# A change to a kernel

A Trainium2 kernel in raw Bass. Each change is traced through the code before it is run; then its result is given, and at the end why.

## The inputs

From the reference program:

~~~python
D_MODEL = 1024
BATCH = 1
SEQ = 256
DEPTH = 1
CHUNK = 64
N_ATTN_HEADS = 8
HEAD_DIM = 64
ATTN_WIDTH = N_ATTN_HEADS * HEAD_DIM
CONV_GROUPS = 8
CONV_WIDTH_CH = 512
CONV_K = 3
Q_BLOCK = 128
FFN_HIDDEN = int(math.ceil(8 * D_MODEL / 3 / 256) * 256)
RMS_EPS = 1e-6
_COLS = [ATTN_WIDTH, ATTN_WIDTH, ATTN_WIDTH, N_ATTN_HEADS,
         CONV_WIDTH_CH, CONV_WIDTH_CH, CONV_WIDTH_CH,
         D_MODEL, D_MODEL]
IN_COLS = sum(_COLS)
_SPLITS = list(np.cumsum(_COLS)[:-1])
DEPTH_2 = 2
N_MIXERS = 2
N_HEADS = 8
HEAD_DIM_2 = D_MODEL // N_HEADS
DIFF_HALF = HEAD_DIM_2 // 2
MOBA_BLOCK = 256
MOBA_TOPK = 3
D_FF = -(-8 * D_MODEL // (3 * 256)) * 256
N_BUCKETS = 32
MAX_EXACT = N_BUCKETS // 2
MAX_DISTANCE = 2048
N_MOBA_LAYERS = (DEPTH_2 + 1) // 2
N_DIFF_LAYERS = DEPTH_2 // 2
NEG_INF = -1e30
_drawn_inputs = setup_inputs
def setup_inputs(seed=0):
    out = dict(first_inputs(seed))
    for name, value in second_inputs(seed + 1).items():
        if name != "x":
            out[name + "_2"] = value
    return out
def setup_inputs(seed=0):
    import zlib
    import numpy as np
    out = dict(_drawn_inputs(seed))
    spreads = {}
    factors = {'ada_b_2': 3.645}
    for name, (base, spread) in spreads.items():
        noise = np.random.default_rng([zlib.crc32(name.encode()), seed]).standard_normal(out[name].shape)
        drawn = base * np.exp(spread * noise) if base else spread * noise
        out[name] = __import__('jax').numpy.asarray(drawn.astype(out[name].dtype))
    for name, factor in factors.items():
        out[name] = (out[name] * factor).astype(out[name].dtype)
    return out
~~~

## The kernel

This version passes the check below. Parts that the changes do not touch are left out, as marked.

~~~python
import math
from contextlib import ExitStack
import concourse.bass as bass
from concourse import mybir
F32 = mybir.dt.float32
F32R = mybir.dt.float32r
ALU = mybir.AluOpType
ACT = mybir.ActivationFunctionType
AX_X = mybir.AxisListType.X
P = 128
S = 256
NT = S // P
D = 1024
KC = D // P
H = 8
HD1 = 64
AW = H * HD1
AC = AW // P
HD2 = D // H
DIFF = HD2 // 2
FF = -(-8 * D // (3 * 256)) * 256
FG = FF // 256
BUCKETS = 32
EPS = 1e-6
NEG = -1e30
LAMBDA_INIT = 0.8 - 0.6 * math.exp(-0.3 * 1)
SLAB = 2048
# ... lines 28 to 34 stand in the diff
MOD_GAIN = {(layer, part, what): N_MOD + KC * (4 * layer + 2 * part + (what == 2))
            for layer in range(2) for part in range(2) for what in (1, 2)}
IDENT, FLIP, TRI, ONES = 0, P, 2 * P, 3 * P
MASK = ONES + P
N_CONST = MASK + S
BIAS_W = 3 * P
GAIN_SLOT = {"mix": 0, "ffn": 1, (0, 0): 2, (0, 1): 0, (1, 0): 1, (1, 1): 2}
W0, W1 = slice(0, P), slice(P, 3 * P)
# ... lines 43 to 67 left out
def load_order():
# ... lines 69 to 71 left out
    after = {}
    for b, (lo, hi) in enumerate(plan):
        for k in range(KC):
            at = lo + k * (hi - lo) // (KC - 1) if b else (4 + k if k < 2 else 14 + 2 * (k - 2))
# ... lines 76 to 80 left out
STREAM = load_order()
SLOT = {m: i % N_RAW for i, (kind, m) in enumerate(STREAM) if kind == "main"}
def moving_order(blocks):
    first = [(0, i, c) for i, cs in enumerate(blocks) for c in cs]
# ... lines 85 to 87 left out
        self.sem, self.count, self.at = sem, 0, {}
    def up(self, *keys, by=1):
        self.count += by
        for key in keys:
            assert key not in self.at, key
            self.at[key] = self.count
        return self.sem, by
class Lane:
    def __init__(self, engine):
        self.engine, self.passed, self.next, self.slabs = engine, {}, 0, 0
    def wait_ge(self, signal, *keys):
        for key in keys:
            while key not in signal.at:
                yield
            value = signal.at[key]
            if self.passed.get(id(signal), 0) < value:
                self.passed[id(signal)] = value
                self.engine.wait_ge(signal.sem, value)
    def items(self, n):
        while self.slabs <= n and self.next < len(STREAM):
            i, (kind, m) = self.next, STREAM[self.next]
            self.next += 1
            self.slabs += kind == "main"
            yield i, kind, m
# ... lines 112 to 118 left out
def build_program(nc, dram, out):
    with ExitStack() as ctx:
        def sb(name, shape, dt=F32):
            return ctx.enter_context(nc.sbuf_tensor(name, shape, dt))
        signals = []
        def sig(name):
            signals.append(Signal(ctx.enter_context(nc.semaphore(name))))
            return signals[-1]
        with ExitStack() as arriving:
            raw = [arriving.enter_context(nc.sbuf_tensor(f"raw{i}", [P, SLAB], F32)) for i in range(N_RAW)]
        low = [sb(f"low{i}", [P, SLAB], F32R) for i in range(N_RAW)]
        high = [sb(f"high{i}", [P, SLAB], F32R) for i in range(N_HI)]
        x_res = sb("x_res", [P, NT, D])
        h_hi = sb("h_hi", [P, KC, S], F32R)
        h_lo = sb("h_lo", [P, KC, S], F32R)
# ... lines 134 to 136 left out
        work_v = sb("work_v", [P, NT, D])
        bias = sb("bias", [P, H, S])
        gain = [sb(f"gain{i}", [P, D]) for i in range(3)]
# ... lines 140 to 144 left out
        prob_t = [sb(f"prob_t{i}", [P, 3 * P]) for i in range(2)]
        const = sb("const", [P, N_CONST])
        cols = sb("cols", [P, N_COLUMNS])
        mod_cols = sb("mod_cols", [P, 8, KC])
        stat = sb("stat", [P, 32])
# ... lines 150 to 153 left out
        wf_raw = sb("wf_raw", [P, KC * H])
# ... lines 155 to 160 left out
        ident_r = sb("ident_r", [H, H], F32R)
        diff_stat = sb("diff_stat", [P, NT * H])
        minus_half = sb("minus_half", [P, NT * H])
        psum = [ctx.enter_context(nc.psum_tensor(f"psum{i}", [P, 512], F32)) for i in range(8)]
# ... lines 165 to 173 stand in the diff
        gain_in = [sig(f"gain_in{i}") for i in range(3)]
        stored = sig("stored")
        rounded, squared, affined, evacuated, hi_made, exped, probs_copied, small_act = (sig(n) for n in (
            "rounded", "squared", "affined", "evacuated", "hi_made", "exped", "probs_copied", "small_act"))
        rest, summed, modulated, joined, scaled, h_hi_made, h_lo_made, gained, x_made, produced, lo_made = (sig(n) for n in (
            "rest", "summed", "modulated", "joined", "scaled", "h_hi_made", "h_lo_made", "gained", "x_made", "produced", "lo_made"))
        squared_dve = sig("squared_dve")
# ... lines 181 to 187 stand in the diff
        flip = const[:, FLIP:FLIP + P]
        tri = const[:, TRI:ONES + P]
        mask = const[:, MASK:MASK + S]
        work_a = work[:, 0:NT * D]
        work_b = work[:, NT * D:].rearrange("p (k n) -> p k n", k=KC)
        heads = work[:, :].rearrange("p (h n) -> p h n", h=H)
        qT = work_b[:, 0:AC, :]
        kT = work_b[:, AC:2 * AC, :]
# ... lines 196 to 202 left out
        def col(name, a=0, n=None):
            o, w = COLUMNS[name]
            return cols[:, o + a:o + a + (w if n is None else n)]
        def half_of(t, c):
            return slice((2 * t + c) * 512, (2 * t + c + 1) * 512)
        def tile_of(t):
            return slice(t * P, (t + 1) * P)
        def pair(i):
            return psum[i][:, :].rearrange("p (k n) -> p k n", k=2)
        bank_of = {}
        owner = {i: [] for i in range(8)}
        turn = [0]
        def bank(key, *freed, at=None):
            if at is None:
                at = turn[0] % 4
                turn[0] += 1
            for signal, done in owner[at]:
                yield from pe.wait_ge(signal, done)
            owner[at] = list(freed)
# ... lines 222 to 229 stand in the diff
            at = 4 * layer + 2 * part
            return mod_cols[:, at, :], mod_cols[:, at + 1, :], [(modulated, (layer, part, 0)), (modulated, (layer, part, 1))]
        GROUPS = [[(0, 4), (4, 8)], [(0, 2), (2, 6), (6, 8)]]
        PIECES = [[[(0, 2), (2, 4)], [(4, 8)]], [[(0, 1), (1, 2)], [(2, 4), (4, 6)], [(6, 8)]]]
        ALL_PIECES = [[p for g in PIECES[t] for p in g] for t in range(NT)]
        def pe_turn(stage, t):
            for g, (a, b) in enumerate(GROUPS[t]):
# ... lines 237 to 243 stand in the diff
        def act_affine(stage, t, g):
            scale, shift, given = columns_of(stage)
            a, b = GROUPS[t][g]
            yield from act.wait_ge(turned, (stage, t, g))
            for signal, key in given:
                yield from act.wait_ge(signal, key)
            for k in range(a, b):
                o, to = psum[bank_of[stage, t, g]][:, (k - a) * P:(k - a + 1) * P], work_b[:, k, tile_of(t)]
                if shift is None:
                    m = nc.scalar.activation(to, o, ACT.Copy, scale=scale[:, k:k + 1])
# ... lines 254 to 266 stand in the diff
                *h_lo_made.up(*((stage, t, k) for k in range(a, b))))
        def act_square(src, key, t, c, base):
            nc.scalar.activation(work_v[:, t, c * 512:(c + 1) * 512], src, ACT.Square, scale=D ** -0.5,
# ... lines 270 to 276 stand in the diff
            yield from pool.wait_ge(signal, key)
            yield from pool.wait_ge(small_pool, "halves")
            nc.gpsimd.tensor_tensor(sums, sums, minus_half[:, 0:n], ALU.pow).then_inc(*powed.up(key))
        def dve_scale_x(stage, t):
            yield from dve.wait_ge(powed, ("x", stage, t))
            for c in range(2):
                nc.vector.tensor_scalar(work_a[:, half_of(t, c)], x_res[:, t, c * 512:(c + 1) * 512],
                                        stat[:, 2 * t:2 * t + 1], None, ALU.mult).then_inc(*scaled.up((stage, t, c)))
        POST = {0: ("out1", "mix"), 1: (("down", 0), "ffn"), 2: ("moba_o", (0, 0)), 3: (("down", 1), (0, 1)),
# ... lines 286 to 291 left out
        def act_post_norm(stage):
            tag, _ = POST[stage]
            for signal, key in FREE[stage]:
                yield from act.wait_ge(signal, key)
            def square_y(t, c):
                yield from act.wait_ge(slab, ("sum", tag, t, c))
# ... lines 298 to 316 left out
        def dve_gain(stage, t, c):
            slot = GAIN_SLOT[POST[stage][1]]
            yield from dve.wait_ge(squared, ("y", stage, t, c))
            nc.vector.tensor_tensor(work_a[:, half_of(t, c)], psum[4 + 2 * t + c][:, :],
                                    gain[slot][:, c * 512:(c + 1) * 512], ALU.mult).then_inc(*gained.up((stage, t, c)))
        def dve_post_norm(stage):
# ... lines 323 to 325 left out
            def make_x(t):
# ... lines 327 to 330 left out
                for c in range(2):
                    x = x_res[:, t, c * 512:(c + 1) * 512]
                    nc.vector.scalar_tensor_tensor(
                        out=x, in0=work_a[:, half_of(t, c)], scalar=stat[:, 4 + 2 * t:5 + 2 * t], in1=x,
                        op0=ALU.mult, op1=ALU.add).then_inc(*x_made.up((stage, t, c)))
# ... lines 336 to 357 left out
        def dve_modulation(layer, part, what):
# ... lines 359 to 363 left out
            if what == 0:
                nc.vector.tensor_tensor(place, o, b, ALU.add).then_inc(*modulated.up(key))
                return
            nc.vector.scalar_tensor_tensor(out=o, in0=o, scalar=2.0 - what, in1=b, op0=ALU.add, op1=ALU.add).then_inc(
# ... lines 368 to 370 left out
            nc.vector.tensor_tensor(place, o, mod_given[:, g:g + KC], ALU.mult).then_inc(*modulated.up(key))
        def pool_gain(layer, part, stage):
# ... lines 373 to 375 left out
            nc.gpsimd.dma_start(column, gain_col[:, n, :], allow_slow_non_contiguous=True).then_inc(*gain_out[n].up("column", by=16))
# ... lines 377 to 379 left out
            nc.gpsimd.dma_start(gain[slot][:, :], gain_dram[n].partition_broadcast(P)).then_inc(
                *gain_in[slot].up((layer, part), by=16))
        def sp_load(i):
            kind, m = STREAM[i]
            src = dram["ada"][m] if kind == "ada" else dram[MAIN[m][0]][MAIN[m][1]]
            if i >= N_RAW:
                before, b = STREAM[i - N_RAW]
# ... lines 387 to 397 stand in the diff
            nc.vector.tensor_tensor(low[i % N_RAW][:, s], raw[i % N_RAW][:, s], high[n % N_HI][:, s].bitcast(F32),
                                    ALU.subtract).then_inc(*rest.up(key))
        def dve_sum(i, m):
            raw_rows = raw[i % N_RAW][:, :].rearrange("p (a n) -> p a n", a=2)
            yield from dve.wait_ge(raw_in[i % N_RAW], i)
            yield from dve.wait_ge(small_act, "c")
            for a in range(2):
                w = raw_rows[:, a, :]
                last = nc.vector.tensor_tensor_reduce(
                    out=w, in0=w, in1=c_row[:, :], scale=1.0, scalar=0.0, op0=ALU.mult, op1=ALU.add,
                    accum_out=mod_raw[:, 2 * m + a:2 * m + a + 1])
            section, at = divmod(m, KC // 2)
# ... lines 410 to 436 left out
        h_tok = (lambda k, t: h_hi[:, k, tile_of(t)], lambda k, t: h_lo[:, k, tile_of(t)])
# ... lines 438 to 441 left out
        def pe_still(name, index, data, ready, freed, alias=(), kcs=KC, n_chunks=2):
            n = NUM[name, index]
            hi, lo = data
            yield from pe.wait_ge(rest, n)
            wh = high[n % N_HI][:, :].rearrange("p (k n) -> p k n", k=kcs)
            wl = low[SLOT[n]][:, :].rearrange("p (k n) -> p k n", k=kcs)
            for b, j0 in enumerate(range(0, n_chunks, 2)):
                o = yield from bank((name, index, b), *freed[b])
                for k in range(kcs):
                    for signal, key in ready(k):
                        yield from pe.wait_ge(signal, key)
                    for j in (j0, j0 + 1):
                        to = o[:, (j - j0) * S:(j - j0 + 1) * S]
                        a, r = wh[:, k, j * P:(j + 1) * P], wl[:, k, j * P:(j + 1) * P]
                        first, last = k == 0 and j == j0, k == kcs - 1
                        nc.tensor.matmul(to, a, hi(k), start=first, stop=False)
                        nc.tensor.matmul(to, a, lo(k), start=False, stop=False)
                        m = nc.tensor.matmul(to, r, hi(k), start=False, stop=last and j > j0)
            m.then_inc(*slab.up(n, (name, index), *alias))
        def pe_moving(name, parts, data, ready, kcs, k_all, freed, tag, between={}):
            hi, lo = data
            parts_n, seen = [NUM[name, p[0]] for p in parts], set()
            for t, i, c in moving_order([p[2] for p in parts]):
# ... lines 465 to 479 stand in the diff
                    vh, vl = wh[:, k, j * 512:(j + 1) * 512], wl[:, k, j * 512:(j + 1) * 512]
                    nc.tensor.matmul(psum[b][:, :], hi(k0 + k, t), vh, start=first, stop=False)
                    nc.tensor.matmul(psum[b][:, :], hi(k0 + k, t), vl, start=False, stop=False)
                    m = nc.tensor.matmul(psum[b][:, :], lo(k0 + k, t), vh, start=False, stop=last)
                done = t == NT - 1 and c == blocks[-1]
                final = k0 + kcs == k_all
                m.then_inc(*slab.up(*((n,) if done else ()), *((("sum", tag, t, c),) if final else ())))
                if (t, i, c) in between:
                    yield from between[t, i, c]()
        def freed_by_norm(stage):
            return lambda t, c: [(gained, (stage, t, c)), (squared, ("y", stage, t, c))]
        def freed_by_values(tag):
            return lambda t, c: [(evacuated, ("values", tag, t, c))]
# ... lines 493 to 495 left out
        def pe_wide(name, data, ready, stage, first={}, second={}):
# ... lines 497 to 500 left out
        def act_values(tag, c):
            for t in range(NT):
                yield from act.wait_ge(slab, ("sum", tag, t, c))
                nc.scalar.activation(work_v[:, t, c * 512:(c + 1) * 512], psum[4 + 2 * t + c][:, :], ACT.Copy).then_inc(
                    *evacuated.up(("values", tag, t, c)))
        FFN = [("gate_up1", "down1", 0, 0, 1), ("gate_up2", "down2", 0, 2, 3), ("gate_up2", "down2", 1, 4, 5)]
# ... lines 507 to 510 left out
        def pe_down(f, *groups, between={}):
            _, down, base, _, behind = FFN[f]
# ... lines 513 to 517 left out
        def pe_rows(f, t):
            gate_up, _, base, before, _ = FFN[f]
            o = yield from bank(("rows", f, t), (evacuated, ("silu row", f, t)), (produced, ("row", f, t)))
            for a in range(2):
                n = NUM[gate_up, base * 2 * FG + a * FG]
                yield from pe.wait_ge(rest, n)
# ... lines 524 to 526 left out
                for k in range(KC):
                    yield from pe.wait_ge(h_lo_made, (before, t, k))
# ... lines 529 to 556 left out
        def pe_ffn(f, meanwhile={}):
            gate_up, _, base, before, behind = FFN[f]
# ... lines 559 to 573 left out
        def act_ffn(f):
            gate_up, down, base, _, _ = FFN[f]
# ... lines 576 to 594 left out
        def dve_ffn(f, meanwhile={}):
            gate_up, down, base, _, _ = FFN[f]
# ... lines 597 to 667 left out
        def dve_biased(tag, h, i):
# ... lines 669 to 672 left out
            for t, w in enumerate((W0, W1)):
# ... lines 674 to 677 left out
                else:
                    m = nc.vector.tensor_tensor_reduce(
                        out=z[:, w], in0=o[:, w], in1=bias[:, h, P:S] if t == 0 else bias[:, h, :],
                        scale=1.0, scalar=-3e38, op0=ALU.add, op1=ALU.max, accum_out=s[:, 6 + t:7 + t])
# ... lines 682 to 732 left out
        def act_y_hi(tag, k, signal, done, src, scale=1.0):
# ... lines 734 to 737 left out
        def dve_y_lo(tag, k, src, scale=None):
# ... lines 739 to 747 left out
        def pe_attend1(n):
# ... lines 749 to 761 left out
            if n < H:
# ... lines 763 to 767 left out
                def minus_c(o, w):
                    row = ident_r[:, h:h + 1].to_broadcast([H, P])
# ... lines 770 to 845 left out
        def act_apply_pairs(*pairs):
            for h, _ in pairs:
                yield from act.wait_ge(produced, ("o", h))
                for a in range(2 * NT):
                    yield from act.wait_ge(squared, ("o", h, a - 1) if a else ("o", h - 2, 2 * NT - 1) if h else ("x", 3, 1, 1))
                    nc.scalar.activation(
                        lam_pr[:, :], heads[:, h + a // NT, tile_of(a % NT)], ACT.Square,
                        accum_out=diff_stat[:, NT * h + a:NT * h + a + 1]).then_inc(*squared.up(("o", h, a)))
        def dve_apply_pairs(*pairs):
            for h, _ in pairs:
                yield from dve.wait_ge(applied, ("diff", h))
                nc.vector.tensor_copy(heads[:, h:h + 2, 0:S], pair(bank_of["o", h])).then_inc(*produced.up(("o", h)))
                sums = diff_stat[:, NT * h:NT * h + 2 * NT]
                yield from dve.wait_ge(squared, ("o", h, 2 * NT - 1))
                nc.vector.tensor_scalar(sums, sums, 1.0 / HD2, EPS, ALU.mult, ALU.add).then_inc(*joined.up(("o", h)))
        def dve_scale_pairs(*pairs):
            for h0 in pairs:
                yield from dve.wait_ge(powed, ("o", h0))
                for h in (h0, h0 + 1):
# ... lines 865 to 867 left out
                    m.then_inc(*scaled.up(("o", h)))
        def pe_turn_pairs(*pairs):
            for h in (h for h0 in pairs for h in (h0, h0 + 1)):
                o = yield from bank(("rows", h), *y_bank("diff", h))
                yield from pe.wait_ge(scaled, ("o", h))
                for t in range(NT):
                    m = nc.tensor.transpose(o[:, tile_of(t)], heads[:, h, tile_of(t)], ident)
                m.then_inc(*turned.up(("rows", h)))
        def act_turn_pairs(*pairs):
            for h in (h for h0 in pairs for h in (h0, h0 + 1)):
                yield from act.wait_ge(turned, ("rows", h))
                yield from act_y_hi("diff", h, turned, ("rows", h), psum[bank_of["rows", h]][:, 0:S], subln_sc[:, 0:1])
        def dve_turn_pairs(*pairs):
            for h in (h for h0 in pairs for h in (h0, h0 + 1)):
                yield from dve.wait_ge(hi_made, ("diff", h))
                yield from dve_y_lo("diff", h, psum[bank_of["rows", h]][:, 0:S], subln_sc[:, 0:1])
# ... lines 884 to 899 stand in the diff
                for signal, key in ready(k):
                    yield from pe.wait_ge(signal, key)
                vh, vl = wf_hi[:, k * H:(k + 1) * H], wf_lo[:, k * H:(k + 1) * H]
                nc.tensor.matmul(o[0:H, 0:S], vh, h_hi[:, k, :], start=k == 0, stop=False)
                nc.tensor.matmul(o[0:H, 0:S], vh, h_lo[:, k, :], start=False, stop=False)
                m = nc.tensor.matmul(o[0:H, 0:S], vl, h_hi[:, k, :], start=False, stop=k == KC - 1)
            m.then_inc(*small_pe.up("logits"))
            yield from pe_moving("v1", [(1, KC // 2, (0,))], h_tok, ready, KC // 2, KC, freed_by_values("v1"), "v1")
# ... lines 908 to 910 left out
            m.then_inc(*small_pe.up("gates"))
# ... lines 912 to 916 left out
            yield from pe.wait_ge(small_dve, "logf")
            yield from pe.wait_ge(const_in, "const")
# ... lines 919 to 925 left out
            m.then_inc(*small_pe.up("sums"))
# ... lines 927 to 953 left out
            for tag, before, behind in (("moba", 1, 2), ("diff", 3, 4)):
                ready, v = h_ready(before), tag + "_v"
# ... lines 956 to 981 left out
                else:
# ... lines 983 to 986 left out
                    yield from pe_attend(tag, 9)
                    yield from pe_turn_pairs(0, 2)
                    yield from pe_apply_pairs((4, None), (6, None))
# ... lines 990 to 1012 stand in the diff
            yield from act.wait_ge(c_in, "c")
            nc.scalar.activation(c_row[:, :], c_row[:, :], ACT.Silu).then_inc(*small_act.up("c"))
            yield from act.wait_ge(small_dve, "u")
            nc.scalar.activation(a_f, u_f, ACT.Abs).then_inc(*small_act.up("abs"))
            yield from act.wait_ge(small_act, "abs")
            nc.scalar.activation(a_f, a_f, ACT.Exp, scale=-1.0).then_inc(*small_act.up("exp"))
            yield from act.wait_ge(small_dve, "one")
            nc.scalar.activation(l_f, a_f, ACT.Ln).then_inc(*small_act.up("ln"))
            yield from act.wait_ge(small_dve, "lambdas")
            nc.scalar.activation(lam_sb[:, 0:2], lam_sb[:, 0:2], ACT.Exp).then_inc(*small_act.up("lambdas"))
            def query(g):
                yield from act_next("qk1", g)
                yield from act.wait_ge(slab, ("qk1", g))
                yield from act.wait_ge(h_lo_made, ("in", 1, KC - 1))
                nc.scalar.activation(qT[:, 2 * g:2 * g + 2, :], pair(bank_of["qk1", g, 0]), ACT.Copy, scale=HD1 ** -0.5).then_inc(
# ... lines 1028 to 1030 left out
            yield from act.wait_ge(small_dve, "cq")
            nc.scalar.activation(ident_r[:, :], ident[0:H, 0:H], ACT.Copy)
            nc.scalar.activation(ck_hi[:, :], psum[bank_of["sums"]][0:H, S:2 * S], ACT.Copy).then_inc(*small_act.up("ck"))
# ... lines 1034 to 1037 left out
            for g in range(2):
                yield from act_next("mix", 2 + g)
                yield from act.wait_ge(slab, ("mix", 2 + g))
                nc.scalar.activation(zc[:, 2 * g:2 * g + 2, :], pair(bank_of["mix", 2 + g, 0]), ACT.Copy).then_inc(
# ... lines 1042 to 1045 left out
                for j in range(2 * g, 2 * g + 2):
                    yield from act.wait_ge(produced, ("z", g))
                    nc.scalar.activation(ya[:, j, :], zc[:, j, :], ACT.Copy, scale=col("conv", 3 * j + 2, 1)).then_inc(
                        *small_act.up(("tap", j)))
            for g in range(2):
                yield from act_next("mix", g)
                yield from act.wait_ge(produced, ("conv", g))
                nc.scalar.activation(y_hi[:, AC + 2 * g:AC + 2 * g + 2, :], ya[:, 2 * g:2 * g + 2, :], ACT.Copy).then_inc(
                    *hi_made.up(("conv", g)))
                yield from act_attend1(6 + g)
            for n, place in enumerate((gate_c, gate_a)):
                for g in range(4):
                    index = 6 + 4 * n + g
                    yield from act_next("mix", index)
                    yield from act.wait_ge(slab, ("mix", index))
                    yield from act.wait_ge(lo_made, ("conv", 1))
                    nc.scalar.activation(place[:, 2 * g:2 * g + 2, :], pair(bank_of["mix", index, 0]), ACT.Sigmoid).then_inc(
# ... lines 1063 to 1084 left out
            for tag, behind in (("moba", 2), ("diff", 4)):
# ... lines 1086 to 1088 left out
                for g in range(4):
                    for what, index, scale in (("q", g, Q_SCALE[tag]), ("k", 4 + g, 1.0)):
                        yield from act_next(tag + "_qk", index)
                        yield from act.wait_ge(slab, (tag + "_qk", index))
                        if g == 0 and what == "q":
                            yield from act.wait_ge(h_lo_made, (behind - 1, 1, KC - 1))
                        to = heads[:, 2 * g:2 * g + 2, 0:S] if what == "q" else heads[:, 2 * g:2 * g + 2, S:2 * S]
                        nc.scalar.activation(to, pair(bank_of[tag + "_qk", index, 0]), ACT.Copy, scale=scale).then_inc(
# ... lines 1097 to 1127 left out
                    yield from act_apply_pairs((4, None), (6, None))
                    yield from wide("diff_o", ({}, {0: lambda: act_turn_pairs(4, 6)}))
                yield from act_post_norm(behind)
                yield from act_ffn(1 if tag == "moba" else 2)
# ... lines 1132 to 1164 stand in the diff
            yield from dve_next("v1", 1)
            yield from dve.wait_ge(small_pe, "gates")
            yield from dve.wait_ge(cols_in, "cols")
            nc.vector.tensor_tensor(u_f, psum[bank_of["gates"]][:, 0:NT * H], col("b_f"), ALU.add).then_inc(*small_dve.up("u"))
            yield from dve.wait_ge(small_act, "exp")
            nc.vector.tensor_scalar(a_f, a_f, 1.0, None, ALU.add).then_inc(*small_dve.up("one"))
            yield from dve.wait_ge(small_act, "ln")
            nc.vector.scalar_tensor_tensor(out=logf, in0=u_f, scalar=0.0, in1=l_f, op0=ALU.min, op1=ALU.subtract).then_inc(
                *small_dve.up("min"))
            yield from dve.wait_ge(small_dve, "min")
            nc.vector.tensor_scalar(nlogf, logf, -1.0, None, ALU.mult).then_inc(*small_dve.up("logf"))
# ... lines 1176 to 1179 left out
            m.then_inc(*small_dve.up("products"))
            yield from dve.wait_ge(small_dve, "products")
            nc.vector.tensor_reduce(lam_sb[:, 0:2], lam_pr[:, :].rearrange("p (a n) -> p a n", a=2), AX_X, ALU.add).then_inc(
                *small_dve.up("lambdas"))
            yield from dve.wait_ge(small_act, "lambdas")
            nc.vector.scalar_tensor_tensor(out=lam_sb[:, 2:3], in0=lam_sb[:, 0:1], scalar=LAMBDA_INIT, in1=lam_sb[:, 1:2],
                                           op0=ALU.add, op1=ALU.subtract).then_inc(*small_dve.up("lambda"))
            nc.vector.tensor_scalar(subln_sc[:, :], col("subln"), 1.0 - LAMBDA_INIT, None, ALU.mult).then_inc(*small_dve.up("subln"))
            def key(g):
                yield from dve_next("qk1", 2 + g)
                yield from dve.wait_ge(slab, ("qk1", 2 + g))
                nc.vector.tensor_copy(kT[:, 2 * g:2 * g + 2, :], pair(bank_of["qk1", 2 + g, 0])).then_inc(*produced.up(("k1", g)))
            yield from dve_next("qk1", 0)
            yield from key(0)
            yield from dve.wait_ge(small_pe, "sums")
            nc.vector.tensor_copy(c_q[:, :], psum[bank_of["sums"]][:, 0:NT * H]).then_inc(*small_dve.up("cq"))
            yield from dve.wait_ge(small_act, "ck")
            nc.vector.tensor_tensor(ck_lo[:, :], psum[bank_of["sums"]][0:H, S:2 * S], ck_hi[:, :].bitcast(F32), ALU.subtract).then_inc(
# ... lines 1198 to 1202 left out
            for g in range(2):
# ... lines 1204 to 1207 left out
                yield from dve.wait_ge(slab, ("mix", 4 + g))
                yield from dve.wait_ge(evacuated, ("zc", g))
                nc.vector.tensor_tensor(zc[:, two, :], pair(bank_of["mix", 4 + g, 0]), zc[:, two, :], ALU.mult).then_inc(
# ... lines 1211 to 1236 left out
            for n, place in enumerate((gate_c, gate_a)):
                for half in range(2):
                    yield from dve_next("branch", 2 * n + half, AHEAD + n * (half + 1))
                    for b in range(2):
# ... lines 1241 to 1249 left out
                        nc.vector.tensor_tensor(gate_a[:, two, :], gate_a[:, two, :], gate_c[:, two, :], ALU.add).then_inc(
                            *produced.up(("merged", g)))
                        yield from dve.wait_ge(hi_made, ("merged", g))
                        nc.vector.tensor_tensor(h_lo[:, two, :], gate_a[:, two, :], h_hi[:, two, :].bitcast(F32), ALU.subtract).then_inc(
# ... lines 1254 to 1265 left out
            for tag, behind in (("moba", 2), ("diff", 4)):
# ... lines 1267 to 1296 left out
                    yield from dve_apply_pairs((4, None), (6, None))
                    yield from dve_scale_pairs(4, 6)
                    yield from wide("diff_o", ({}, {0: lambda: dve_turn_pairs(4, 6)}))
                yield from dve_post_norm(behind)
# ... lines 1301 to 1313 stand in the diff
                slot = GAIN_SLOT[name]
                nc.gpsimd.dma_start(gain[slot][:, :], dram[name + "_post"][0].partition_broadcast(P)).then_inc(
                    *gain_in[slot].up(name, by=16))
            yield from pool_post_norm(0)
# ... lines 1318 to 1325 left out
            for h in range(0, H, 2):
                yield from pool_power(joined, ("o", h), diff_stat[:, NT * h:NT * h + 2 * NT], 2 * NT)
            yield from pool_post_norm(4)
# ... lines 1329 to 1343 stand in the diff
                    s = slice(c * 512, (c + 1) * 512)
                    nc.sync.dma_start(out[t * P:(t + 1) * P, s], x_res[:, t, s]).then_inc(*stored.up((t, c), by=16))
            yield from sp.wait_ge(stored, (NT - 1, 1))
        write_together(signals, [tensor(), scalar(), vector(), gpsimd(), sync()])
def kernel(**inputs):
# ... lines 1349 to 1356 left out
    def columns(v):
        return v.reshape(-1, P).T
    w_in = a["w_in"][0]
    rest = 3 * AW + H
# ... lines 1361 to 1363 left out
    half = BUCKETS // 2
    far = half + (np.log(n / half) / math.log(2048 / half) * (BUCKETS - half)).astype(np.int32)
    bucket = np.where(rel < half, rel, np.minimum(far, BUCKETS - 1))
    bucket = np.where(rel < 0, BUCKETS, bucket)
    bucket_of = (bucket[None, :] == np.arange(BUCKETS + 1)[:, None]).astype(np.float32)
    const = np.zeros((P, N_CONST), np.float32)
    row, s = np.arange(P)[:, None], np.arange(S)[None, :]
    const[:, IDENT:IDENT + P] = np.eye(P)
    const[:, ONES:ONES + P] = 1.0
    const[:, FLIP:FLIP + P] = np.eye(P)[::-1]
# ... lines 1374 to 1380 stand in the diff
        "lam": np.broadcast_to(a["diff_lambda_2"][0].reshape(1, -1), (P, 4 * DIFF)),
    }
    arrays = {
        "x": a["x"][0],
        "cols": np.concatenate([small[k] for k in COLUMNS], axis=1),
        "const": const,
# ... lines 1387 to 1391 left out
        "mix": slabs(w_in[:, rest:], KC, 256),
        "branch": np.concatenate([slabs(a["w_branch"][0, i], AC, 512) for i in range(2)]),
        "out1": slabs(a["w_out"][0], KC // 2, 512),
        "gate_up1": slabs(a["w_gate_up"][0], KC, 256),
        "down1": slabs(a["w_down"][0], 2, D),
        "gate_up2": np.concatenate([slabs(a["ffn_w_in_2"][i], KC, 256) for i in range(2)]),
        "down2": np.concatenate([slabs(a["ffn_w_out_2"][i], 2, D) for i in range(2)]),
# ... lines 1399 to 1405 stand in the diff
        arrays[name + "_v"] = slabs(w[:, 2 * D:], KC // 2, 512)
        arrays[name + "_o"] = slabs(a[name + "_w_o_2"][0], KC // 2, 512)
    nc = bacc.Bacc("TRN2", target_bir_lowering=False, num_devices=1, dynamic_dma_scratch_size=2048)
    arrays = {"in_" + k: put(v) for k, v in arrays.items()}
    dram = {k[3:]: nc.dram_tensor(k, v.shape, mybir.dt.from_np(v.dtype), kind="ExternalInput").ap() for k, v in arrays.items()}
    out = nc.dram_tensor("out", (S, D), F32, kind="ExternalOutput").ap()
    build_program(nc, dram, out)
    result = run(nc, [arrays], core_ids=[0])
    return result.results[0]["out"].reshape(1, S, D)
~~~

## The check

Each version is built for the chip and then run in the instruction-level simulator with its race detector on. The run must end, and the outputs must be finite and agree with the reference within bounds. A version can fail by a data race, a semaphore race, a deadlock, NaN or inf, wrong values, a read of memory that it has not written, or a refusal by the build. The simulator fills memory that was never written with NaN and refuses most reads of bytes that still belong to an earlier tile.

## Change 1, to the kernel above

~~~diff
--- before.py
+++ after.py
@@ -28,7 +28,7 @@
 N_RAW, N_HI = 8, 6
 AHEAD = 3
 COLUMNS = {}
-for _name, _n in (("mix_pre", KC), ("ffn_pre", KC), ("conv", 3 * AC), ("subln", 1), ("b_f", NT * H), ("lam", 4 * DIFF)):
+for _name, _n in (("ffn_pre", KC), ("conv", 3 * AC), ("subln", 1), ("b_f", NT * H), ("lam", 4 * DIFF)):
     COLUMNS[_name] = (sum(w for _, w in COLUMNS.values()), _n)
 N_COLUMNS = sum(w for _, w in COLUMNS.values())
 N_MOD = 12 * KC
@@ -165,9 +165,9 @@
         gain_dram = nc.dram_tensor("gain_dram", (4, D), F32, kind="Internal").ap()
         bias_dram = nc.dram_tensor("bias_dram", (H, BIAS_W), F32, kind="Internal").ap()
         raw_in = [sig(f"raw_in{i}") for i in range(N_RAW)]
-        raw_first = sig("raw_first")
+        raw_first = [sig(f"raw_first{i}") for i in range(2)]
         x_in = [sig(f"x_in{t}") for t in range(NT)]
-        const_in, cols_in, ident_in, wf_in = (sig(n) for n in ("const_in", "cols_in", "ident_in", "wf_in"))
+        const_in, cols_in, ident_in, wf_in, row_in = (sig(n) for n in ("const_in", "cols_in", "ident_in", "wf_in", "row_in"))
         table_in, table_out, diagonal_in = (sig(n) for n in ("table_in", "table_out", "diagonal_in"))
         c_in, mod_in = sig("c_in"), sig("mod_in")
         gain_out = [sig(f"gain_out{i}") for i in range(4)]
@@ -181,7 +181,6 @@
         biased, topped, inverted, weighted, small_dve = (sig(n) for n in ("biased", "topped", "inverted", "weighted", "small_dve"))
         slab, turned, scored, applied, gathered, small_pe = (sig(n) for n in (
             "slab", "turned", "scored", "applied", "gathered", "small_pe"))
-        scaled_pool = sig("scaled_pool")
         powed, small_pool = sig("powed"), sig("small_pool")
         pe, act, dve, pool, sp = Lane(nc.tensor), Lane(nc.scalar), Lane(nc.vector), Lane(nc.gpsimd), Lane(nc.sync)
         ident = const[:, IDENT:IDENT + P]
@@ -222,8 +221,6 @@
             bank_of[key] = at
             return psum[at]
         def columns_of(stage):
-            if stage == "in":
-                return col("mix_pre"), None, [(cols_in, "cols")]
             if stage == 0:
                 return col("ffn_pre"), None, [(cols_in, "cols")]
             layer, part = {1: (0, 0), 2: (0, 1), 3: (1, 0), 4: (1, 1)}[stage]
@@ -237,7 +234,7 @@
                 o = yield from bank((stage, t, g), (affined, (stage, t, b - 1)), at=7 if g == 2 else None)
                 for k in range(a, b):
                     yield from pe.wait_ge(ident_in, "ident")
-                    yield from pe.wait_ge(*((scaled_pool, k // 4) if stage == "in" and t else (scaled, (stage, t, k // 4))))
+                    yield from pe.wait_ge(scaled, (stage, t, k // 4))
                     at = t * D + k * P
                     m = nc.tensor.transpose(o[:, (k - a) * P:(k - a + 1) * P], work_a[:, at:at + P], ident)
                 m.then_inc(*turned.up((stage, t, g)))
@@ -254,13 +251,38 @@
                 else:
                     m = nc.scalar.activation(to, o, ACT.Identity, scale=scale[:, k:k + 1], bias=shift[:, k:k + 1])
                 m.then_inc(*affined.up((stage, t, k)))
+        FIRST = [(0, 2), (2, 4), (4, 8)]
+        def pe_first(t):
+            for a, b in FIRST:
+                o = yield from bank(("in", t, a), (h_lo_made, ("in", t, a)))
+                yield from pe.wait_ge(ident_in, "ident")
+                yield from pe.wait_ge(scaled, ("in", t, a // 4))
+                for k in range(a, b):
+                    at = t * D + k * P
+                    m = nc.tensor.transpose(o[:, (k - a) * P:(k - a + 1) * P], work_a[:, at:at + P], ident)
+                m.then_inc(*turned.up(("in", t, a)))
+        def first_of(t, a, b):
+            return psum[bank_of["in", t, a]][:, 0:(b - a) * P].rearrange("p (k n) -> p k n", n=P)
+        def act_first(t, a, b):
+            yield from act.wait_ge(turned, ("in", t, a))
+            nc.scalar.activation(h_hi[:, a:b, tile_of(t)], first_of(t, a, b), ACT.Copy).then_inc(*hi_made.up(("in", t, a)))
+        def dve_first(t, a, b):
+            yield from dve.wait_ge(hi_made, ("in", t, a))
+            nc.vector.tensor_tensor(h_lo[:, a:b, tile_of(t)], first_of(t, a, b), h_hi[:, a:b, tile_of(t)].bitcast(F32),
+                                    ALU.subtract).then_inc(*h_lo_made.up(*(("in", t, k) for k in range(a, b))))
+        def dve_scale_first(t):
+            yield from dve.wait_ge(powed, ("x", "in", t))
+            for c in range(2):
+                yield from dve.wait_ge(small_pe, ("row", c))
+                nc.vector.scalar_tensor_tensor(
+                    out=work_a[:, half_of(t, c)], in0=x_res[:, t, c * 512:(c + 1) * 512], scalar=stat[:, 2 * t:2 * t + 1],
+                    in1=psum[5 + 2 * c][:, :], op0=ALU.mult, op1=ALU.mult).then_inc(*scaled.up(("in", t, c)))
         H_USED = {0: [("sum", "out1", t, 1) for t in range(NT)], 1: [("up", 0)] * NT, 2: [("sum", "moba_v", 1, 1)] * NT,
                   3: [("up", 1)] * NT, 4: [("sum", "diff_v", 1, 1)] * NT}
         def dve_split_h(stage, t, a, b):
             s, w = slice(a, b), tile_of(t)
             yield from dve.wait_ge(affined, (stage, t, b - 1))
-            if stage != "in":
-                yield from dve.wait_ge(slab, H_USED[stage][t])
+            yield from dve.wait_ge(slab, H_USED[stage][t])
             nc.vector.tensor_copy(h_hi[:, s, w], work_b[:, s, w]).then_inc(*h_hi_made.up((stage, t, a)))
             yield from dve.wait_ge(h_hi_made, (stage, t, a))
             nc.vector.tensor_tensor(h_lo[:, s, w], work_b[:, s, w], h_hi[:, s, w].bitcast(F32), ALU.subtract).then_inc(
@@ -270,7 +292,7 @@
                                  accum_out=stat[:, base + 2 * t + c:base + 2 * t + c + 1]).then_inc(*squared.up(key))
         def dve_join(key, t, base):
             a = stat[:, base + 2 * t:base + 2 * t + 1]
-            yield from dve.wait_ge(squared, (*key, 0), *(() if key[1] == "in" else ((*key, 1),)))
+            yield from dve.wait_ge(squared, (*key, 0), *(() if key == ("x", "in", 0) else ((*key, 1),)))
             nc.vector.scalar_tensor_tensor(out=a, in0=a, scalar=EPS, in1=stat[:, base + 2 * t + 1:base + 2 * t + 2],
                                            op0=ALU.add, op1=ALU.add).then_inc(*joined.up(key))
         def pool_power(signal, key, sums, n):
@@ -387,11 +409,12 @@
                 yield from sp.wait_ge(*((slab, b) if before == "main" else (summed, b)))
             nc.sync.dma_start(raw[i % N_RAW][:, :], src).then_inc(*raw_in[i % N_RAW].up(i, by=16))
         def act_round(i, n, s=slice(0, SLAB), key=None):
-            yield from act.wait_ge(*((raw_first, "a") if key == (0, "a") else (raw_in[i % N_RAW], i)))
+            yield from act.wait_ge(*((raw_in[i % N_RAW], i) if key in (None, (0, 2)) else (raw_first[key[1]], key)))
             if n >= N_HI:
                 yield from act.wait_ge(slab, n - N_HI)
             nc.scalar.activation(high[n % N_HI][:, s], raw[i % N_RAW][:, s], ACT.Copy).then_inc(
                 *rounded.up(n if key is None else key))
+        FIRST_PIECES = [slice(0, 512), slice(512, 1024), slice(1024, SLAB)]
         def dve_rest(i, n, s=slice(0, SLAB), key=None):
             key = n if key is None else key
             yield from dve.wait_ge(rounded, key)
@@ -465,15 +488,15 @@
                 (_, k0, blocks), n = parts[i], parts_n[i]
                 if i not in seen:
                     seen.add(i)
-                    yield from pe.wait_ge(rest, (0, "a") if n == 0 else n)
+                    yield from pe.wait_ge(rest, (0, 0) if n == 0 else n)
                 wh = high[n % N_HI][:, :].rearrange("p (k n) -> p k n", k=kcs)
                 wl = low[SLOT[n]][:, :].rearrange("p (k n) -> p k n", k=kcs)
                 b, j = 4 + 2 * t + c, blocks.index(c)
                 if k0 == 0:
                     yield from bank((name, t, c), *freed(t, c), at=b)
                 for k in range(kcs):
-                    if n == 0 and k == kcs // 2:
-                        yield from pe.wait_ge(rest, n)
+                    if n == 0 and k in (1, 2):
+                        yield from pe.wait_ge(rest, (0, k))
                     for signal, key in ready(k0 + k, t):
                         yield from pe.wait_ge(signal, key)
                     first, last = k0 + k == 0, k0 + k == k_all - 1
@@ -884,16 +907,23 @@
         def values_part(index):
             return [(index, index % 2 * (KC // 2), (index // 2,))]
         def tensor():
-            blank = prob_t[0]
+            zeros, ones = prob_t[0][:, 0:P], prob_t[0][0:1, P:2 * P]
             def keep_busy(n):
                 for _ in range(n):
-                    nc.tensor.matmul(psum[7][:, 0:P], blank[:, 0:P], blank[:, 0:P], start=True, stop=True)
+                    nc.tensor.matmul(psum[6][:, 0:P], zeros, zeros, start=True, stop=True)
             yield from pe.wait_ge(small_dve, "blank")
-            keep_busy(14)
-            yield from pe_turn("in", 0)
-            keep_busy(10)
+            keep_busy(5)
+            yield from pe.wait_ge(small_dve, "ones")
+            yield from pe.wait_ge(row_in, "row")
+            for c in range(2):
+                o = yield from bank(("row", c), (scaled, ("in", 1, c)), at=5 + 2 * c)
+                nc.tensor.matmul(o[:, :], ones, gain[2][0:1, c * 512:(c + 1) * 512], start=True, stop=True).then_inc(
+                    *small_pe.up(("row", c)))
+            keep_busy(2)
+            yield from pe_first(0)
+            keep_busy(5)
             ready = h_ready("in")
-            yield from pe_moving("v1", [(0, 0, (0,))], h_tok, ready, KC // 2, KC, freed_by_values("v1"), "v1", {(0, 0, 0): lambda: pe_turn("in", 1)})
+            yield from pe_moving("v1", [(0, 0, (0,))], h_tok, ready, KC // 2, KC, freed_by_values("v1"), "v1", {(0, 0, 0): lambda: pe_first(1)})
             o = (yield from bank("gates", (produced, "logits"), (small_dve, "u")))
             yield from pe.wait_ge(small_dve, "wf")
             for k in range(KC):
@@ -990,23 +1020,29 @@
                     yield from pe_wide("diff_o", y_tok, rows, behind, {}, {(0, 0, 1): lambda: pe_turn_pairs(4, 6)})
                 yield from pe_ffn(1 if tag == "moba" else 2)
         def scalar():
+            nc.scalar.dma_start(x_res[:, 0, 512:], dram["x"][tile_of(0), 512:]).then_inc(*x_in[0].up("right", by=16))
             nc.scalar.dma_start(ident, dram["const"][:, IDENT:IDENT + P]).then_inc(*ident_in.up("ident", by=16))
-            for t in range(NT):
-                nc.scalar.dma_start(x_res[:, t, 512:], dram["x"][tile_of(t), 512:]).then_inc(*x_in[t].up("right", by=16))
+            second = FIRST_PIECES[1]
+            nc.scalar.dma_start(raw[0][:, second], dram["v1"][0][:, second]).then_inc(*raw_first[1].up((0, 1), by=16))
+            nc.scalar.dma_start(x_res[:, 1, 512:], dram["x"][tile_of(1), 512:]).then_inc(*x_in[1].up("right", by=16))
+            nc.scalar.dma_start(wf_raw[:, :], dram["wf"]).then_inc(*wf_in.up("wf", by=16))
             nc.scalar.dma_start(cols[:, :], dram["cols"]).then_inc(*cols_in.up("cols", by=16))
             yield from act.wait_ge(x_in[0], "left", "right")
             act_square(x_res[:, 0, 0:512], ("x", "in", 0, 0), 0, 0, 0)
+            for i, kind, m in act.items(0):
+                for n in range(2):
+                    yield from act_round(0, 0, FIRST_PIECES[n], (0, n))
             yield from act.wait_ge(x_in[1], "left", "right")
-            act_square(x_res[:, 1, 0:512], ("x", "in", 1, 0), 1, 0, 0)
-            for i, kind, m in act.items(0):
-                yield from act_round(0, 0, slice(0, SLAB // 2), (0, "a"))
-            yield from act_affine("in", 0, 0)
-            yield from act_round(0, 0, slice(SLAB // 2, SLAB))
-            yield from act_affine("in", 0, 1)
+            for c in range(2):
+                act_square(x_res[:, 1, c * 512:(c + 1) * 512], ("x", "in", 1, c), 1, c, 0)
+            for a, b in FIRST[:2]:
+                yield from act_first(0, a, b)
+            yield from act_round(0, 0, FIRST_PIECES[2], (0, 2))
+            yield from act_first(0, *FIRST[2])
             yield from act.wait_ge(wf_in, "wf")
             nc.scalar.activation(wf_hi[:, :], wf_raw[:, :], ACT.Copy).then_inc(*small_act.up("wf"))
-            for g in range(3):
-                yield from act_affine("in", 1, g)
+            for a, b in FIRST:
+                yield from act_first(1, a, b)
             yield from act_split(AHEAD)
             yield from act_next("v1", 1)
             yield from act_values("v1", 0)
@@ -1132,33 +1168,28 @@
                 yield from act_post_norm(behind + 1)
         def vector():
             nc.vector.memset(prob_t[0][:, 0:P], 0.0).then_inc(*small_dve.up("blank"))
-            def square_right(t):
-                x = x_res[:, t, 512:]
-                nc.vector.tensor_tensor_reduce(
-                    out=work_v[:, t, 512:], in0=x, in1=x, scale=1.0 / D, scalar=0.0, op0=ALU.mult, op1=ALU.add,
-                    accum_out=stat[:, 2 * t + 1:2 * t + 2]).then_inc(*squared_dve.up(t))
+            nc.vector.memset(prob_t[0][0:1, P:2 * P], 1.0).then_inc(*small_dve.up("ones"))
             yield from dve.wait_ge(x_in[0], "left", "right")
-            square_right(0)
-            yield from dve.wait_ge(squared_dve, 0)
+            x = x_res[:, 0, 512:]
+            nc.vector.tensor_tensor_reduce(
+                out=work_v[:, 0, 512:], in0=x, in1=x, scale=1.0 / D, scalar=0.0, op0=ALU.mult, op1=ALU.add,
+                accum_out=stat[:, 1:2]).then_inc(*squared_dve.up("right"))
+            yield from dve.wait_ge(squared_dve, "right")
             yield from dve_join(("x", "in", 0), 0, 0)
-            yield from dve.wait_ge(x_in[1], "left", "right")
-            square_right(1)
-            yield from dve.wait_ge(squared_dve, 1)
+            yield from dve_scale_first(0)
+            for i, kind, m in dve.items(0):
+                yield from dve_rest(0, 0, FIRST_PIECES[0], (0, 0))
+            yield from dve_first(0, *FIRST[0])
             yield from dve_join(("x", "in", 1), 1, 0)
-            yield from dve_scale_x("in", 0)
-            (a, b), *others = PIECES[0][0]
-            yield from dve_split_h("in", 0, a, b)
-            for i, kind, m in dve.items(0):
-                yield from dve_rest(0, 0, slice(0, SLAB // 2), (0, "a"))
-            for a, b in others:
-                yield from dve_split_h("in", 0, a, b)
-            yield from dve_rest(0, 0, slice(SLAB // 2, SLAB))
-            for a, b in PIECES[0][1]:
-                yield from dve_split_h("in", 0, a, b)
+            yield from dve_rest(0, 0, FIRST_PIECES[1], (0, 1))
+            yield from dve_first(0, *FIRST[1])
+            yield from dve_rest(0, 0, FIRST_PIECES[2], (0, 2))
+            yield from dve_scale_first(1)
+            yield from dve_first(0, *FIRST[2])
+            for a, b in FIRST:
+                yield from dve_first(1, a, b)
             yield from dve.wait_ge(small_act, "wf")
             nc.vector.tensor_tensor(wf_lo[:, :], wf_raw[:, :], wf_hi[:, :].bitcast(F32), ALU.subtract).then_inc(*small_dve.up("wf"))
-            for a, b in ALL_PIECES[1]:
-                yield from dve_split_h("in", 1, a, b)
             yield from dve_split(AHEAD)
             yield from dve.wait_ge(small_pe, "logits")
             nc.vector.tensor_copy(logits, psum[bank_of["gates"]][0:H, 0:S]).then_inc(*produced.up("logits"))
@@ -1301,13 +1332,10 @@
                 yield from dve_ffn(1 if tag == "moba" else 2)
                 yield from dve_post_norm(behind + 1)
         def gpsimd():
+            nc.gpsimd.dma_start(gain[2][0:1, :], dram["mix_pre"]).then_inc(*row_in.up("row", by=16))
             nc.gpsimd.memset(minus_half[:, :], -0.5).then_inc(*small_pool.up("halves"))
             for t in range(NT):
                 yield from pool_power(joined, ("x", "in", t), stat[:, 2 * t:2 * t + 1], 1)
-            yield from pool.wait_ge(powed, ("x", "in", 1))
-            for c in range(2):
-                nc.gpsimd.tensor_scalar(work_a[:, half_of(1, c)], x_res[:, 1, c * 512:(c + 1) * 512], stat[:, 2:3], None,
-                                        ALU.mult).then_inc(*scaled_pool.up(c))
             nc.gpsimd.dma_start(c_row[:, :], dram["c"].partition_broadcast(P)).then_inc(*c_in.up("c", by=16))
             nc.gpsimd.dma_start(mod_given[:, :], dram["mod_given"]).then_inc(*mod_in.up("given", by=16))
             for name in ("mix", "ffn"):
@@ -1329,15 +1357,15 @@
             yield from pool_gain(1, 1, 2)
             yield from pool_post_norm(5)
         def sync():
-            for t in range(NT):
-                nc.sync.dma_start(x_res[:, t, 0:512], dram["x"][tile_of(t), 0:512]).then_inc(*x_in[t].up("left", by=16))
-            first, half = dram["v1"][0], SLAB // 2
-            nc.sync.dma_start(raw[0][:, 0:half], first[:, 0:half]).then_inc(*raw_first.up("a", by=16))
-            nc.sync.dma_start(raw[0][:, half:], first[:, half:]).then_inc(*raw_in[0].up(0, by=16))
-            nc.sync.dma_start(const[:, FLIP:], dram["const"][:, FLIP:]).then_inc(*const_in.up("const", by=16))
-            nc.sync.dma_start(wf_raw[:, :], dram["wf"]).then_inc(*wf_in.up("wf", by=16))
+            nc.sync.dma_start(x_res[:, 0, 0:512], dram["x"][tile_of(0), 0:512]).then_inc(*x_in[0].up("left", by=16))
+            a, _, c = FIRST_PIECES
+            nc.sync.dma_start(raw[0][:, a], dram["v1"][0][:, a]).then_inc(*raw_first[0].up((0, 0), by=16))
+            nc.sync.dma_start(x_res[:, 1, 0:512], dram["x"][tile_of(1), 0:512]).then_inc(*x_in[1].up("left", by=16))
+            nc.sync.dma_start(raw[0][:, c], dram["v1"][0][:, c]).then_inc(*raw_in[0].up(0, by=16))
             for i in range(1, len(STREAM)):
                 yield from sp_load(i)
+                if i == 2:
+                    nc.sync.dma_start(const[:, FLIP:], dram["const"][:, FLIP:]).then_inc(*const_in.up("const", by=16))
             for t in range(NT):
                 for c in range(2):
                     yield from sp.wait_ge(x_made, (5, t, c))
@@ -1374,7 +1402,7 @@
     const[:, TRI:TRI + P] = row <= s[:, 0:P]
     const[:, MASK:MASK + S] = np.where(s > row + P, NEG, 0.0)
     small = {
-        "mix_pre": columns(a["norm_mix_pre"][0]), "ffn_pre": columns(a["norm_ffn_pre"][0]),
+        "ffn_pre": columns(a["norm_ffn_pre"][0]),
         "conv": a["conv_w"][0].reshape(3, AC, P).transpose(2, 1, 0).reshape(P, 3 * AC),
         "subln": columns(a["diff_subln_g_2"][0]),
         "b_f": np.broadcast_to(np.concatenate([a["b_f"][0]] * NT)[None, :], (P, NT * H)),
@@ -1399,7 +1427,7 @@
         "ada": np.concatenate([put(w.T.reshape(-1, 2, P, D).transpose(0, 2, 1, 3)).reshape(-1, P, SLAB) for w in a["ada_w_2"]]),
         "c": a["c_2"][0],
         "mod_given": np.concatenate([columns(a["ada_b_2"].reshape(-1)), columns(a["norm_g_2"].reshape(-1))], axis=1),
-        "mix_post": a["norm_mix_post"], "ffn_post": a["norm_ffn_post"],
+        "mix_pre": a["norm_mix_pre"], "mix_post": a["norm_mix_post"], "ffn_post": a["norm_ffn_post"],
     }
     for name, w in qkv.items():
         arrays[name + "_qk"] = slabs(w[:, 0:2 * D], KC, 256)
~~~

### Trace

1. Hunks in order.
 - `mix_pre` leaves COLUMNS, so `cols` narrows by 8.
 - `raw_first` becomes two semaphores, `row_in` is added and `scaled_pool` goes.
 - `columns_of("in")` goes, and `pe_turn` waits only on `scaled`.
 - FIRST, `pe_first`, `act_first`, `dve_first` and `dve_scale_first` are new (banks 0-3, 5, 7, `h_hi`, `h_lo`, `work_a`).
 - `dve_split_h` always waits on `slab`; the `dve_join` condition changes.
 - `act_round` selects its semaphore by key; FIRST_PIECES is added.
 - `pe_moving` waits on `(0, 0)`, `(0, 1)`, `(0, 2)`.
 - `tensor` gains row matmuls into banks 5 and 7, and `keep_busy` moves to bank 6.
 - `scalar`, `vector`, `gpsimd` and `sync` get a new prologue.
 - Host: `mix_pre` becomes its own array.

2. Host and columns. `small` and COLUMNS both lose `mix_pre`, so the concatenation and offsets agree. `columns_of` was its only printed reader, through the removed branch. `a["norm_mix_pre"]` is indexed `[0]` before the change, so it is (1, 1024), matching `gain[2][0:1, :]`. The DMA writes 4096 bytes to one partition.

3. Does the row matmul read only written bytes? `ones` is `prob_t[0][0:1, P:2*P]`, set to 1.0 by DVE with `small_dve.up("ones")`; PE waits on it. `gain[2][0:1, ...]` comes from the Pool DMA, and PE waits on `row_in` at 16. K=1, M=128, N=512, fp32: exactly one 2 KiB bank, all 128 partitions. The result is the gain row on every partition. `zeros` is covered by the wait on "blank".

4. Banks 5 and 7. `bank(("row", c), (scaled, ("in", 1, c)), at=5 + 2*c)` records the release on the second tile's multiply. DVE waits `small_pe` ("row", c), then reads `psum[5 + 2*c]`. v1 has c=0 alone and so takes neither bank 5 nor bank 7; in the later `pe_moving` calls bank 5 serves t=0, c=1; bank 7 serves t=1, c=1, or a turn with `at=7`. All go through `bank`, which waits for `scaled` ("in",1,c). `scaled` counts are 1, 2 for t=0 and 3, 4 for t=1, so the value waited on covers both reads. `keep_busy` writes bank 6, which nobody reads until v1 t=1, c=0 starts with `start=first` true on the same engine; the skill page on TensorE has matmuls complete in program order. No collision arises between banks 5/7 and 6.

5. Rotating banks in `pe_first`. t=0 groups take 0, 1, 2; t=1 groups take 3, 0, 1. Reuse of 0 waits `h_lo_made` ("in",0,0), and of 1 waits ("in",0,2). Both keys exist, since `dve_first` registers k in range(a, b). Could ACT still be reading the bank? DVE waits `hi_made` ("in",t,a) before its subtraction, so `h_lo_made` implies that ACT's read is done. ACT and DVE therefore never read one bank together, as the Trainium skill's "PSUM — Partial Sum Buffer" demands even for read against read. "gates" now takes bank 2 and waits on ("in",0,4). Later automatic banks are shifted, but each still passes the owner list. Group (4, 8) fills 512 columns.

6. Do transposes see finished input? a=0 and a=2 wait half 0; a=4 waits half 1. k=0..3 lie in columns 0-511 and k=4..7 in 512-1023. `work_a` for t=1 is now written by DVE instead of Pool, and PE waits on `scaled` for it. The product is x * rstd * gain, the same mathematics as gain applied after transposition. One input is SBUF and one PSUM, which VectorE allows.

7. Statistics. t=0: ACT writes stat 0 and DVE writes stat 1; `dve_join` waits squared (...,0), and `squared_dve` "right" is waited separately. t=1: ACT writes stats 2 and 3; the key is not ("x","in",0), so both squared keys are waited on. Pool's power waits `joined`, and `dve_scale_first` waits `powed`. `work_v` squares precede `act_values`, whose slab wait sits downstream of all of them.

8. First slab pieces: 0-511, 512-1023, 1024-2047, with kcs=4 at 512 columns each, so k=0, k=1, then k=2 and 3. Key (0,0) waits `raw_first[0]`, (0,1) waits `raw_first[1]`, and (0,2) waits `raw_in[0]` key 0. Each receives exactly the matching DMA. `rest` counts 1, 2, 3; PE waits before k=0, 1, 2. The plain key 0 is no longer produced in `rounded` or `rest`. Does a waiter remain? `pe_moving` remaps n==0; `pe_still` and `pe_rows` use other slabs. `sp_load(8)` waits `slab` 0, signalled at t=1, after all three rests. No printed waiter on key 0 is left.

9. `h_hi_made` and `affined` for "in" also vanish. `h_ready` is left out. `h_hi_made` only ever carried piece starts, so a per-k ready wait fits `h_lo_made`, as `pe_rows` shows. `query` waits `h_lo_made` ("in",1,7), registered by the last `dve_first`. PE reading ACT-written `h_hi` is covered transitively.

10. Deadlock walk. ACT: square, round (0,0), (0,1), square t=1 twice, first 0/2 of t=0, round (0,2), first 4, wf, three firsts. DVE: square, join 0, scale 0, rest (0,0), first 0, join 1, rest (0,1), first 2, rest (0,2), scale 1, first 4, three firsts, wf. PE: rows, `pe_first(0)`, v1 t=0, `pe_first(1)`, v1 t=1. ACT's first of t=0 needs PE, which needs scale 0; scale 0 needs only join 0, Pool and the rows. Join 1 needs ACT squares issued earlier. Rest (0,2) needs ACT's third round, behind turned groups 0 and 2 of t=0, already possible. Scale 1 needs Pool only, and PE's second turn follows. No cycle.

11. `gain[2]` is overwritten later for (0,0) by `pool_gain`. Is that ordered after PE's row read? Its entry lines are left out, but it exports modulated data, produced by DVE after that engine waited on ("row",1). The chain covers both PE reads. Later `prob_t[0]` writers depend on far later PE work.

12. x semaphores: left and right share `x_in[t]`. `scalar` is traced before `sync`, so right=16 and left=32; the first wait asked is "left", 32, the full sum. An intermediate value is never relied on, as the Trainium skill's "DMA: Bandwidth & Descriptors" warns against. `raw_first` was split, so its two in-flight DMAs do not mix. `wf_raw` and `const` loads keep their signals. Semaphores grow by one.

13. Removed Pool waits guarded only the removed multiply; the following `c_row` and `mod_given` loads write untouched buffers.

14. Weighing: the riskiest new access is DVE's read of banks 5 and 7 against later matmuls, closed by `(scaled, ("in", 1, c))` in `bank`. Residual risk is in left-out lines and the shifted bank rotation. The forecast is a pass.

Verdict before the run: it passes the check (chance of passing: 86 in 100).

### Result

The version passed the check.

## Why change 1 passed

A near version failed with a data race:

~~~text
PsumBankConflict: PSUM bank conflict (core 0): DVE READ(psum0) and the earlier Activation READ(psum0) both use PSUM bank 0, partitions 0-31, and nothing orders them: the earlier instruction is Activation instruction #13 and engine DVE is only synchronized with Activation instructions through #12.
Prior Instruction I-126 : ACT Activation out=[dt.float32r@h_hi_set+512:[[2048, 128], [256, 2], [1, 128]]] in=[dt.float32@psum0_set+256:[[512, 128], [1, 256]], 0, 1, 0] func=ActivationFunctionType.Copy  update:S[hi_made]++1
[cut]
~~~

From that version to this one:

~~~diff
--- before.py
+++ after.py
@@ -254,17 +254,16 @@
         FIRST = [(0, 2), (2, 4), (4, 8)]
         def pe_first(t):
-            for g in range(2):
-                o = yield from bank(("in", t, g), *((h_lo_made, ("in", t, k)) for k in range(4 * g, 4 * g + 4)))
+            for a, b in FIRST:
+                o = yield from bank(("in", t, a), (h_lo_made, ("in", t, a)))
                 yield from pe.wait_ge(ident_in, "ident")
-                yield from pe.wait_ge(scaled, ("in", t, g))
-                for k in range(4):
-                    at = t * D + (4 * g + k) * P
-                    m = nc.tensor.transpose(o[:, k * P:(k + 1) * P], work_a[:, at:at + P], ident)
-                m.then_inc(*turned.up(("in", t, g)))
+                yield from pe.wait_ge(scaled, ("in", t, a // 4))
+                for k in range(a, b):
+                    at = t * D + k * P
+                    m = nc.tensor.transpose(o[:, (k - a) * P:(k - a + 1) * P], work_a[:, at:at + P], ident)
+                m.then_inc(*turned.up(("in", t, a)))
         def first_of(t, a, b):
-            o = psum[bank_of["in", t, a // 4]][:, (a % 4) * P:(a % 4 + b - a) * P]
-            return o.rearrange("p (k n) -> p k n", n=P)
+            return psum[bank_of["in", t, a]][:, 0:(b - a) * P].rearrange("p (k n) -> p k n", n=P)
         def act_first(t, a, b):
-            yield from act.wait_ge(turned, ("in", t, a // 4))
+            yield from act.wait_ge(turned, ("in", t, a))
             nc.scalar.activation(h_hi[:, a:b, tile_of(t)], first_of(t, a, b), ACT.Copy).then_inc(*hi_made.up(("in", t, a)))
         def dve_first(t, a, b):
@@ -912,5 +911,5 @@
             def keep_busy(n):
                 for _ in range(n):
-                    nc.tensor.matmul(psum[3][:, 0:P], zeros, zeros, start=True, stop=True)
+                    nc.tensor.matmul(psum[6][:, 0:P], zeros, zeros, start=True, stop=True)
             yield from pe.wait_ge(small_dve, "blank")
             keep_busy(5)
~~~

The change could most easily have broken where ACT and DVE both read the transposed first tile out of PSUM. `act_first` copies a group into `h_hi`; `dve_first` then subtracts from the same bank after ACT's `hi_made` for that group only. In the passing version `pe_first` runs `for a, b in FIRST:` and calls `bank(("in", t, a), ...)` once per group. Tile 0 takes banks 0, 1, 2 and tile 1 takes 3, 0, 1. The wait `dve.wait_ge(hi_made, ("in", t, a))` therefore covers ACT's only read of that bank. Reuse of banks 0 and 1 waits on `h_lo_made`, DVE's last read.

The near version put four chunks in a bank (`for k in range(4)`), so groups (0, 2) and (2, 4) shared psum0. Its message names ACT's read at `psum0_set+256` writing `h_hi_set+512`: chunks 2 and 3. DVE was synchronised only through ACT #12. The DVE instruction is not printed in full; likely it is the subtraction for chunks 0 and 1.

The deciding rule, in the message and the PSUM skill page, is bank and quadrant, not address, with read against read included. The page adds that such reads raise `PSUM_COLLISION` on the chip and mostly return wrong data. Neither version has a chip run shown.

The trace in hindsight. Step 5 decided it: it recounts banks 0, 1, 2, then 3, 0, 1, asks whether ACT still reads the bank, and closes with `hi_made` and `h_lo_made`. Step 14 weighted banks 5 and 7 as riskiest, while the near version broke in bank 0; the line it names does hold. Steps 9 and 11 rested on left-out lines (`h_ready`, the entry of `pool_gain`), and step 12's order of signals on `write_together`, also left out. The pass settles, for the simulator, the ordering of the `gain[2]` overwrite, the `h_lo_made` waits, the shifted bank rotation and the absence of a cycle. It settles nothing about the chip.

To carry over. When a PSUM tile is handed from one engine to another in pieces, check that a signal per piece matches one bank per piece. If two pieces share a bank and quadrant, the first engine's read of the next piece can meet the second engine's read of the previous one.
